# Multi-layer hybrid network: attention, state space, expert lookup, recurrence, MLPs

A Trainium2 kernel in raw Bass, and a series of changes to it. Each change is traced through the code, then its result is given.

The kernel keeps 256 tokens on chip and runs each engine's program in its own block, while the sync engine streams weight tiles into the four slots of `ring`. The tensor engine accumulates projections in PSUM banks 0 to 3 and runs numbered jobs in banks 4 to 7, with `job_made` and `job_taken` counts handing each bank to the vector or scalar engine and back. In the expert stage the pool engine gathers rows into eight `UV` buffers, and the vector and scalar engines exchange dot products and weights through `dot_ready` and `weight_ready`. Each MLP writes `RL` on the scalar engine and squares it into `HID` on the vector engine, with `pair_taken` and `hidden` counting the steps. The last attention layer adds a position bias from `BIAS` in PSUM, masks the logits, and takes a softmax with its maximum subtracted.

## The inputs

The reference program's inputs, by name, type and shape:

~~~text
x: float32 [1, 256, 1024]
c: float32 [1, 1024]
w_ada: float32 [1, 1024, 6144]
b_ada: float32 [1, 6144]
w_in: float32 [1, 1024, 10272]
conv_w: float32 [1, 4, 3072]
conv_b: float32 [1, 3072]
dt_bias: float32 [1, 32]
a_log: float32 [1, 32]
d_skip: float32 [1, 32]
ssd_norm_w: float32 [1, 2048]
lambda_q1: float32 [1, 64]
lambda_k1: float32 [1, 64]
lambda_q2: float32 [1, 64]
lambda_k2: float32 [1, 64]
da_subln_w: float32 [1, 128]
w_attn_branch: float32 [1, 1024, 1024]
w_ssd_branch: float32 [1, 2048, 1024]
w_out: float32 [1, 1024, 1024]
ln1_g: float32 [1, 1024]
ln1_b: float32 [1, 1024]
peer_w_query: float32 [1, 1024, 2048]
peer_sub_keys: float32 [1, 2, 128, 128]
peer_u: float32 [1, 16384, 1024]
peer_v: float32 [1, 16384, 1024]
ln2_g: float32 [1, 1024]
ln2_b: float32 [1, 1024]
norm_mix_g_2: float32 [2, 1024]
norm_mlp_g_2: float32 [2, 1024]
final_norm_g_2: float32 [1024]
rec_w_in_2: float32 [1, 1024, 2048]
rec_conv_w_2: float32 [1, 4, 1024]
rec_conv_b_2: float32 [1, 1024]
rec_w_a_2: float32 [1, 4, 256, 256]
rec_b_a_2: float32 [1, 1024]
rec_w_x_2: float32 [1, 4, 256, 256]
rec_b_x_2: float32 [1, 1024]
rec_lambda_2: float32 [1, 1024]
rec_w_out_2: float32 [1, 1024, 1024]
att_w_in_2: float32 [1, 1024, 1736]
att_kv_norm_g_2: float32 [1, 128]
att_w_uk_2: float32 [1, 16, 64, 128]
att_w_uv_2: float32 [1, 16, 128, 64]
att_w_o_2: float32 [1, 1024, 1024]
rel_bias_2: float32 [32, 16]
mlp_w_up_2: float32 [2, 1024, 4096]
mlp_w_down_2: float32 [2, 4096, 1024]
~~~

## The kernel

This version passes the check below. Parts that the changes do not touch are left out, as marked.

~~~python
import math
from contextlib import ExitStack
import concourse.bass as bass
import numpy as np
from concourse import mybir
F32 = mybir.dt.float32
U32 = mybir.dt.uint32
ALU = mybir.AluOpType
ACT = mybir.ActivationFunctionType
AX = mybir.AxisListType
P = 128
TOK = 256
TT = TOK // P
D = 1024
DC = D // P
COLS = 256
SLOTS = 4
TILE = DC * COLS
NEG = -3.0e38
FAR = 1.0e30
HEADS = 8
DA_SCALE = 64 ** -0.5
LAMBDA_INIT = 0.8 - 0.6 * math.exp(0.0)
SSD_HEADS = 32
GROUPS = 4
EPS = 1e-5
EPS_2 = 1e-6
ALPHA = 2.0 ** 0.25
TOPK = 16
EXPERTS = 128 * 128
RG_C = 8.0
H_ATT = 16
H_IDX = 8
ATT_SCALE = 64 ** -0.5
IDX_W_SCALE = (8 ** -0.5) * (64 ** -0.5)
KEEP = 64
BUCKETS = 32
WIDE = P + TOK
STREAM = [("q", 1, 4), ("k", 1, 4), ("v", 1, 4), ("xbc", 1, 12), ("z", 1, 8), ("g", 1, 8),
# ... lines 40 to 43 left out
def _number_tiles():
    tile, colt = 0, 0
    for name, groups, cols in STREAM:
        TILE0[name], COLT0[name] = tile, colt
        tile += groups * cols
        colt += 0 if name == "uk_uv" else cols
    return tile
N_TILES = _number_tiles()
PARAMS = [("b_ada", 48), ("conv_w", 96), ("conv_b", 24), ("ssd_norm_w", 16), ("d_skip", 16), ("subln", 1),
# ... lines 53 to 55 left out
ROWS = [("dt_bias", 32), ("a_log", 32), ("lambda_q1", 64), ("lambda_k1", 64), ("lambda_q2", 64), ("lambda_k2", 64)]
CONSTS = [("ident", P), ("ones", P), ("dist", WIDE), ("triu", TOK), ("iota", TOPK), ("flip", P)]
def offsets(table):
    at, out = 0, {}
    for name, n in table:
        out[name] = (at, at + n)
        at += n
    return out, at
# ... lines 64 to 99 left out
JOBS = plan_jobs()
def program(nc, io):
    PO, NPAR = offsets(PARAMS)
    RO, NROW = offsets(ROWS)
    CO, NCON = offsets(CONSTS)
    ctx = ExitStack()
    with ctx:
        def sb(name, shape, dt=F32):
            return ctx.enter_context(nc.sbuf_tensor(name, shape, dt))
        sems = {}
        def S(name):
            if name not in sems:
                sems[name] = ctx.enter_context(nc.semaphore(name))
            return sems[name]
        ring = sb("ring", [P, SLOTS, TILE])
        X = sb("X", [P, DC, TOK])
        H = sb("H", [P, DC, TOK])
        PROJ = sb("PROJ", [P, 72, TOK])
        V = sb("V", [P, TT, D])
        CONV = sb("CONV", [P, 24, TOK])
        AUX = sb("AUX", [P, 32, TOK])
        SCR = sb("SCR", [P, 3840])
# ... lines 122 to 128 left out
        RS = AUX[:, 31, :]
        PS = ctx.enter_context(nc.psum_tensor("PS", [P, 8, 512], F32))
        def pc(name, i=0, n=1):
            a = PO[name][0] + i
            return par[:, a:a + n]
        def row(name):
            return rows[:, RO[name][0]:RO[name][1]]
        def cst(name, a=0, b=None):
            return con[:, CO[name][0] + a:CO[name][1] if b is None else CO[name][0] + b]
        ident, ones = cst("ident"), cst("ones")
        def flat(ap):
            return ap.rearrange("p a b -> p (a b)")
        def over(ap, n):
            return ap.rearrange("p (o k) -> p o k", o=1).broadcast_to([P, n, ap.shape[1]])
        def each(ap, n):
            return ap.rearrange("p a (b o) -> p a b o", o=1).broadcast_to([P, ap.shape[1], ap.shape[2], n])
        Q, K, Z, XBC, G = (PROJ[:, a:b, :] for a, b in ((0, 8), (8, 16), (16, 32), (32, 56), (56, 72)))
        YA, MIX, YS = PROJ[:, 0:8, :], PROJ[:, 8:16, :], PROJ[:, 32:48, :]
        SC = [[SCR[:, (2 * b + j) * WIDE:(2 * b + j + 1) * WIDE] for j in range(2)] for b in range(2)]
        AM = [SCR[:, (4 + b) * WIDE:(5 + b) * WIDE] for b in range(2)]
        AT = [SCR[:, (6 + b) * WIDE:(7 + b) * WIDE] for b in range(2)]
        AB = [SCR[:, (8 + b) * WIDE:(9 + b) * WIDE] for b in range(2)]
        adaW = AUX[:, :, :].rearrange("p (s k) n -> p s k n", s=SLOTS)
        XDT = flat(AUX[:, 0:16, :]).rearrange("p (t n) -> p t n", t=TT)
        CB = flat(AUX[:, 16:22, :]).rearrange("p (g n) -> p g n", g=GROUPS)
        SEG = flat(AUX[:, 22:28, :]).rearrange("p (b n) -> p b n", n=WIDE)
        dt_, dtA, cum, dtx, dty, dtz, arow = (dts[:, i] for i in range(7))
        def bank(job):
            return PS[:, 4 + JOBS[job] % 4, :]
        def wait_made(e, job):
            n = JOBS[job]
            e.wait_ge(S(f"job_made{n % 4}"), n // 4 + 1)
        def made(ins, job):
            ins.then_inc(S(f"job_made{JOBS[job] % 4}"), 1)
        def wait_taken(e, job):
            n = JOBS[job]
            e.wait_ge(S(f"job_taken{n % 4}"), n // 4 + 1)
        def taken(ins, job):
            ins.then_inc(S(f"job_taken{JOBS[job] % 4}"), 1)
        def open_bank(e, job):
            n = JOBS[job]
            if n >= 4:
                e.wait_ge(S(f"job_taken{n % 4}"), n // 4)
            return PS[:, 4 + n % 4, :]
        def colt(name, t):
            return COLT0[name] + t
        def acc(n, c):
            return PS[:, 2 * (n % 2) + c, 0:TOK]
        def wait_column(e, name, t, groups=1):
            last = TILE0[name] + t * groups + groups - 1
            e.wait_ge(S(f"tile_used{last % SLOTS}"), last // SLOTS + 1)
        def evacuated(ins, name, t):
            ins.then_inc(S(f"pair_taken{colt(name, t) % 2}"), 1)
        def wait_evacuated(e, name, t):
            n = colt(name, t)
            e.wait_ge(S(f"pair_taken{n % 2}"), 2 * (n // 2 + 1))
# ... lines 185 to 188 left out
            def __init__(self, eng, name):
                self.eng, self.sem, self.n = eng, S(name), 0
            def did(self, ins):
                ins.then_inc(self.sem, 1)
                self.n += 1
            def settle(self):
                self.eng.wait_ge(self.sem, self.n)
        UV = [flat(AUX[:, 8 * i:8 * i + 8, :]) for i in range(4)] + \
             [flat(CONV[:, 8 * i:8 * i + 8, :]) for i in range(3)] + [flat(V[:, :, :])]
        NB = len(UV)
        BODY = 2 * NB
        SPT = HEADS * TOPK
        NIT = SPT // BODY
        H2T = flat(PROJ[:, 0:8, :]).rearrange("p (t n) -> p t n", t=TT)
        YF = flat(PROJ[:, 8:16, :]).rearrange("p (t n) -> p t n", t=TT)
        QT = PROJ[:, 16:32, :]
        SCO = flat(PROJ[:, 32:48, :]).rearrange("p (t c n) -> p t c n", t=TT, c=16)
        CAND = flat(PROJ[:, 48:64, :]).rearrange("p (t n) -> p t n", t=TT)
        HOT = flat(PROJ[:, 64:72, :])
        HOT2 = flat(PROJ[:, 16:24, :])
        TV = SCR[:, 0:512].rearrange("p (t c k) -> p t c k", t=TT, c=16)
        TI = SCR[:, 512:1024].bitcast(U32).rearrange("p (t c k) -> p t c k", t=TT, c=16)
        TIF = SCR[:, 1024:1536].rearrange("p (t c k) -> p t c k", t=TT, c=16)
        TS = SCR[:, 1536:1792].rearrange("p (t h k) -> p t h k", t=TT, h=HEADS)
        TP = SCR[:, 1792:2048].bitcast(U32).rearrange("p (t h k) -> p t h k", t=TT, h=HEADS)
        TB = SCR[:, 2048:2304].bitcast(U32)
        TAF = SCR[:, 2304:2560].rearrange("p (t h k) -> p t h k", t=TT, h=HEADS)
        TBF = SCR[:, 2560:2816].rearrange("p (t h k) -> p t h k", t=TT, h=HEADS)
        EA = SCR[:, 2816:3072].rearrange("p (t n) -> p t n", t=TT)
        EB = SCR[:, 3072:3328].rearrange("p (t n) -> p t n", t=TT)
        EIDX = SCR[:, 3328:3584].bitcast(U32).rearrange("p (t n) -> p t n", t=TT)
        GT = SCR[:, 3584:3840].rearrange("p (t h k) -> p t h k", t=TT, h=HEADS)
        GS_ = small[:, 128:144]
        G16 = small[:, 160:176]
        DOT = small[:, 176:192]
        GEL = small[:, 192:208]
        W16 = small[:, 208:224]
        PRODS = [flat(PROJ[:, 48 + 4 * i:52 + 4 * i, :]) for i in range(2)]
        GATE, XR, XCV, RR, II, AA, T1, YR = (PROJ[:, 8 * i:8 * i + 8, :] for i in range(8))
        RGW = flat(CONV[:, 0:16, :]).rearrange("p (g n i m) -> p g n i m", g=2, n=8, i=2)
        HID = PROJ[:, 0:32, :]
        RL = [PROJ[:, 32 + i, :] for i in range(8)]
        SQ2 = PROJ[:, 64:72, :]
        BIAS = flat(CONV[:, :, :]).rearrange("p (h n) -> p h n", h=H_ATT)
        QT2, QI, KI, CR, CN = PROJ[:, 0:8, :], PROJ[:, 8:12, :], PROJ[:, 12, :], PROJ[:, 13, :], PROJ[:, 14, :]
        CTOK = PROJ[:, 15, :].rearrange("p (t c) -> p t c", t=TT)
        QLAT = PROJ[:, 16:32, :]
        w8 = flat(PROJ[:, 32:56, :]).rearrange("p (n k) -> p n k", k=WIDE)
        SCW, TMP, TMP2, MSK = w8[:, 0, :], w8[:, 1, :], w8[:, 2, :], w8[:, 3, :]
        PR = [w8[:, 4 + i, :] for i in range(4)]
        PT = [w8[:, 8 + i, :] for i in range(2)]
        OL = [w8[:, 10 + i, 0:TOK] for i in range(4)]
        OT = PROJ[:, 56:64, :]
        WI = small[:, 0:16].rearrange("p (t h) -> p t h", t=TT)
        BVS = AUX[0:16, 0:2, :].rearrange("p a b -> p (a b)")
        WWI = flat(AUX[:, 2:4, :])[:, 0:64].rearrange("p (k h) -> p k h", k=DC)
        SELH = flat(AUX[:, 4:6, :])[0:BUCKETS, 0:WIDE]
        RELB = flat(AUX[:, 6:8, :])[0:BUCKETS, 0:H_ATT]
        SK = flat(AUX[:, 28:30, :])[:, 0:2 * P].rearrange("p (j k) -> p j k", j=2)
        RGC = small[:, 16:32]
        MX, SM = small[:, 32:64], small[:, 64:96]
        def SQA(h):
            return PROJ[:, 8 + h, :]
        ukuv = ring[:, (TILE0["uk_uv"]) % SLOTS, :]
        UK = ukuv[:, 0:1024].rearrange("p (g c) -> p g c", g=8)
        UVV = ukuv[:, 1024:2048].rearrange("p (h v) -> p h v", h=H_ATT)
        block = ctx.enter_context(nc.Block())
        @block.sync
        def _(sp):
            def load(i, s):
                sp.dma_start(ring[:, s, :], io["stream"][SLOTS * i + s]).then_inc(S(f"tile_landed{s}"), 16)
            sp.dma_start(par[:, :], io["par"]).then_inc(S("params_landed"), 16)
            sp.dma_start(con[:, :], io["con"]).then_inc(S("params_landed"), 16)
            sp.dma_start(X[:, :, :], io["xT"]).then_inc(S("x_landed"), 16)
# ... lines 263 to 274 left out
        def _(pe):
            def tile_wait(name, i):
                t = TILE0[name] + i
                pe.wait_ge(S(f"tile_landed{t % SLOTS}"), 16 * (t // SLOTS + 1))
                return ring[:, t % SLOTS, :].rearrange("p (k n) -> p k n", k=DC)
            def tile_done(ins, name, i):
                ins.then_inc(S(f"tile_used{(TILE0[name] + i) % SLOTS}"), 1)
# ... lines 282 to 292 left out
            def sum_chunks(job, src, n, width=TOK):
                o = open_bank(pe, job)
                for k in range(n):
                    mm = pe.matmul(o[:, 0:width], ones, src[:, k, :], start=(k == 0), stop=(k == n - 1))
                made(mm, job)
# ... lines 298 to 318 left out
            def scores(h):
                for j in range(2):
                    o = open_bank(pe, ("s", h, j))
                    q, k = Q[64 * j:64 * j + 64, h, :], K[64 * j:64 * j + 64, h, :]
                    pe.matmul(o[:, 0:P], q[:, 0:P], k[:, 0:P], start=True, stop=True)
                    mm = pe.matmul(o[:, P:WIDE], q[:, P:TOK], k[:, :], start=True, stop=True)
                    made(mm, ("s", h, j))
            def attend_transpose(h):
                o = open_bank(pe, ("t", h))
                pe.wait_ge(S("da_diff"), h + 1)
                a = AM[h % 2]
                pe.transpose(o[:, 0:P], a[:, 0:P], ident)
                pe.transpose(o[:, P:2 * P], a[:, P:2 * P], ident)
                made(pe.transpose(o[:, 2 * P:3 * P], a[:, 2 * P:3 * P], ident), ("t", h))
            def attend(h):
                o = open_bank(pe, ("o", h))
                wait_taken(pe, ("t", h))
                at = AT[h % 2]
                pe.matmul(o[:, 0:TOK], V[:, 0, h * P:(h + 1) * P], at[:, 0:TOK], start=True, stop=False)
                made(pe.matmul(o[:, P:TOK], V[:, 1, h * P:(h + 1) * P], at[:, TOK:WIDE], start=False, stop=True), ("o", h))
# ... lines 339 to 390 left out
            def cum_row(h):
                o = open_bank(pe, ("cr", h))
                pe.matmul(o[:, 0:TOK], dtA[:, 0, h:h + 1].broadcast_to([P, P]), cst("triu"), start=True, stop=False)
                made(pe.matmul(o[:, P:TOK], dtA[:, 1, h:h + 1].broadcast_to([P, P]), cst("triu", 0, P),
                               start=False, stop=True), ("cr", h))
# ... lines 396 to 438 left out
            def key_scores(t):
                wait_evacuated(pe, "query", t)
                for c in (2 * t, 2 * t + 1):
                    o = open_bank(pe, ("sc", c))
                    for u in range(TT):
                        mm = pe.matmul(o[:, u * P:(u + 1) * P], QT[:, c, u * P:(u + 1) * P], SK[:, c % 2, :],
                                       start=True, stop=True)
                    made(mm, ("sc", c))
# ... lines 447 to 451 left out
            key_scores(7)
            pe.wait_ge(S("uv_used7"), 2 * 2 * NIT)
            for i in range(4):
                o = open_bank(pe, ("yt", i))
                for c in range(2):
                    for t in range(TT):
                        mm = pe.transpose(o[:, c * TOK + t * P:c * TOK + (t + 1) * P],
                                          YF[:, t, (2 * i + c) * P:(2 * i + c + 1) * P], ident)
                made(mm, ("yt", i))
            for i in range(4):
                wait_taken(pe, ("yt", i))
# ... lines 463 to 465 left out
            def rms(job, k):
                pe.wait_ge(S("rms_square"), k)
                sum_chunks(job, SQ2, DC)
# ... lines 469 to 474 left out
            for c in range(DC):
                o = open_bank(pe, ("rg", c))
                n, oc = c // 2, c % 2
                for g in range(2):
                    for k in range(2):
                        mm = pe.matmul(o[:, g * TOK:(g + 1) * TOK], RGW[:, g, 2 * n + k, oc, :], XCV[:, 2 * n + k, :],
                                       start=(k == 0), stop=(k == 1))
                made(mm, ("rg", c))
            pe.wait_ge(S("yr_ready"), 1)
            for t in range(4):
                project("rec_out", t, YR)
            def mlp(layer):
                up, down = f"up{layer}", f"down{layer}"
                n0, t0 = COLT0[up], TILE0[up]
                with pe.Fori(0, 4) as i:
                    for s in range(4):
                        n = n0 + s
                        pe.wait_ge(S(f"pair_taken{n % 2}"), 2 * (n // 2) + i * 4)
                        pe.wait_ge(S(f"tile_landed{(t0 + s) % SLOTS}"), 16 * ((t0 + s) // SLOTS + 1) + i * 16)
                        w = ring[:, (t0 + s) % SLOTS, :].rearrange("p (k n) -> p k n", k=DC)
                        for c in range(2):
                            for k in range(DC):
                                mm = pe.matmul(acc(n, c), w[:, k, c * P:(c + 1) * P], H[:, k, :],
                                               start=(k == 0), stop=(k == DC - 1))
                        mm.then_inc(S(f"tile_used{(t0 + s) % SLOTS}"), 1)
                pe.wait_ge(S("hidden"), 32 * (layer + 1))
                n0, t0 = COLT0[down], TILE0[down]
                with pe.Fori(0, 2) as i:
                    for half in range(2):
                        n = n0 + half
                        pe.wait_ge(S(f"pair_taken{n % 2}"), 2 * (n // 2) + i * 2)
                        for g in range(4):
                            s = t0 + 4 * half + g
                            pe.wait_ge(S(f"tile_landed{s % SLOTS}"), 16 * (s // SLOTS + 1) + i * 32)
                            w = ring[:, s % SLOTS, :].rearrange("p (k n) -> p k n", k=DC)
                            for c in range(2):
                                for k in range(DC):
                                    mm = pe.matmul(acc(n, c), w[:, k, c * P:(c + 1) * P], HID[:, g * DC + k, :],
                                                   start=(g == 0 and k == 0), stop=(g == 3 and k == DC - 1))
                            mm.then_inc(S(f"tile_used{s % SLOTS}"), 1)
# ... lines 515 to 518 left out
            pe.wait_ge(S("bias_consts_landed"), 48)
            made(pe.matmul(o[0:16, 0:WIDE], RELB, SELH, start=True, stop=True), "bv")
            rms("rms_mix1", 3)
            pe.wait_ge(S("h_ready"), 5 * DC)
# ... lines 523 to 525 left out
            for t in range(TT):
                for k in range(DC):
                    mm = pe.matmul(o[:, 8 * t:8 * t + 8], H[:, k, t * P:(t + 1) * P], WWI[:, k, :],
                                   start=(k == 0), stop=(k == DC - 1))
            made(mm, "wi")
            o = open_bank(pe, "rms_c")
            pe.wait_ge(S("c_square"), 1)
            made(pe.matmul(o[:, 0:TOK], ones, TMP[:, 0:TOK], start=True, stop=True), "rms_c")
            o = open_bank(pe, "ctok")
            pe.wait_ge(S("cn_ready"), 1)
            pe.transpose(o[:, 0:P], CN[:, 0:P], ident)
            made(pe.transpose(o[:, P:TOK], CN[:, P:TOK], ident), "ctok")
            wait_evacuated(pe, "att_in", 6)
            for h in range(H_IDX):
                o = open_bank(pe, ("dot", h))
                a, b = 64 * (h % 2), 64 * (h % 2) + 64
                pe.matmul(o[:, 0:P], QI[a:b, h // 2, 0:P], KI[a:b, 0:P], start=True, stop=True)
                made(pe.matmul(o[:, P:WIDE], QI[a:b, h // 2, P:TOK], KI[a:b, :], start=True, stop=True), ("dot", h))
            s = TILE0["uk_uv"]
            pe.wait_ge(S(f"tile_landed{s % SLOTS}"), 16 * (s // SLOTS + 1))
            for h in range(H_ATT):
                o = open_bank(pe, ("ql", h))
                a, b = 64 * (h % 2), 64 * (h % 2) + 64
                made(pe.matmul(o[:, 0:TOK], UK[a:b, h // 2, :], QT2[a:b, h // 2, :], start=True, stop=True), ("ql", h))
            def logits(h):
                o = open_bank(pe, ("lg", h))
                if h == 0:
                    pe.wait_ge(S("bias_landed"), 32)
                    for i in range(12, 16):
                        wait_taken(pe, ("ql", i))
                pe.matmul(o[:, 0:WIDE], cst("flip"), BIAS[:, h, :], start=True, stop=False)
                pe.matmul(o[:, 0:P], QLAT[:, h, 0:P], CN[:, 0:P], start=False, stop=False)
                made(pe.matmul(o[:, P:WIDE], QLAT[:, h, P:TOK], CN, start=False, stop=True), ("lg", h))
            logits(0)
            logits(1)
            for h in range(H_ATT):
                if h + 2 < H_ATT:
                    logits(h + 2)
                o = open_bank(pe, ("pt", h))
                pe.wait_ge(S("p_ready"), h + 1)
                p = PR[h % 4]
                pe.transpose(o[:, 0:P], p[:, 0:P], ident)
                pe.transpose(o[:, P:2 * P], p[:, P:2 * P], ident)
                made(pe.transpose(o[:, 2 * P:3 * P], p[:, 2 * P:3 * P], ident), ("pt", h))
                o = open_bank(pe, ("ol", h))
                wait_taken(pe, ("pt", h))
                pt = PT[h % 2]
                pe.matmul(o[:, 0:TOK], CTOK[:, 0, :], pt[:, 0:TOK], start=True, stop=False)
                made(pe.matmul(o[:, P:TOK], CTOK[:, 1, :], pt[:, TOK:WIDE], start=False, stop=True), ("ol", h))
                if h % 2 == 1:
                    o = open_bank(pe, ("ot", h // 2))
                    for e in range(2):
                        wait_taken(pe, ("ol", h - 1 + e))
                        mm = pe.matmul(o[64 * e:64 * e + 64, 0:TOK], UVV[:, h - 1 + e, :], OL[(h - 1 + e) % 4],
                                       start=True, stop=True)
                    if h < H_ATT - 1:
                        made(mm, ("ot", h // 2))
                    else:
                        made(mm, ("ot", h // 2))
                        pe.wait_ge(S(f"job_made{JOBS[('ot', 7)] % 4}"), JOBS[("ot", 7)] // 4 + 1)
                        pe.sem_inc(S(f"tile_used{TILE0['uk_uv'] % SLOTS}"), 1)
# ... lines 587 to 595 left out
        def _(pool):
            pool.wait_ge(S("params_landed"), 32)
            for h in range(HEADS):
                slope = 2.0 ** (-8.0 * (h + 1) / HEADS)
                if h >= 2:
                    wait_taken(pool, ("s", h - 2, 1))
                pool.tensor_scalar(AB[h % 2], cst("dist"), -slope / DA_SCALE, 1.0, ALU.mult, ALU.mult)\
                    .then_inc(S("da_bias"), 1)
            pool.wait_ge(S("experts_ready"), 1)
            for n in range(TT * SPT):
                b = n % NB
                if n >= NB:
                    pool.wait_ge(S(f"uv_used{b}"), n // NB)
                pool.indirect_dma_start(
                    out=UV[b], out_offset=None, in_=io["peer_uv"],
# ... lines 611 to 613 left out
        def _(act):
            st = Steps(act, "act_step")
            def on(*a, **k):
                st.did(act.activation(*a, **k))
# ... lines 618 to 621 left out
            act.wait_ge(S("params_landed"), 32)
            act.activation(small[:, 240:248], pc("c", 0, 8), ACT.Silu).then_inc(S("c_ready"), 1)
            def ada_load(i):
                for s in range(SLOTS):
                    act.wait_ge(S("ada_tiles"), (i - 1) * 4 * DC + 4 * (DC - 1) + s + 1)
                    act.dma_start(flat(adaW[:, s]), io["ada"][4 * i + s]).then_inc(S(f"ada_landed{s}"), 16)
            ada_load(1)
            ada_load(2)
            act.wait_ge(S("h_ready"), DC)
            act.activation(X[:, :, :], X[:, :, :], ACT.Copy, scale=ALPHA).then_inc(S("x_scaled"), 1)
            act.wait_ge(S("lam_dots"), 2)
            act.activation(small[:, 18:20], small[:, 16:18], ACT.Exp).then_inc(S("lam_exp"), 1)
            def copy_out(name, t, dst):
                n = colt(name, t)
                wait_column(act, name, t)
                for c in range(2):
                    evacuated(act.activation(dst(c), acc(n, c), ACT.Copy), name, t)
# ... lines 639 to 644 left out
            def da_exp(h):
                act.wait_ge(S("da_negmax"), h + 1)
                for j in range(2):
                    for t in range(TT):
                        k = 2 * j + t
                        s = SC[h % 2][j][:, 0:P] if t == 0 else SC[h % 2][j][:, P:WIDE]
                        act.activation(s, s, ACT.Exp, bias=small[:, 8 * (h % 2) + k:8 * (h % 2) + k + 1],
                                       accum_out=small[:, 8 * (h % 2) + 4 + k:8 * (h % 2) + 5 + k]).then_inc(S("da_exp"), 1)
            rest = [("xbc", t) for t in range(12)] + [("z", t) for t in range(8)] + [("g", t) for t in range(8)]
            dest = {"xbc": XBC, "z": Z, "g": G}
# ... lines 655 to 692 left out
            def norm_help(k):
                wait_taken(act, f"mean{k}")
                act.activation(PROJ[:, 48:56, :], H[:, :, :], ACT.Square).then_inc(S("ln_square"), 1)
                act.wait_ge(S("ln_inv"), k)
                act.activation(RS[:, :], RS[:, :], ACT.Sqrt).then_inc(S("ln_rstd"), 1)
# ... lines 698 to 700 left out
            act.wait_ge(S("h_ready"), 2 * DC)
            act.activation(X[:, :, :], X[:, :, :], ACT.Copy, scale=ALPHA).then_inc(S("x_scaled"), 1)
            for i in range(4):
                wait_made(act, ("h2", i))
                t, q = i // 2, i % 2
                taken(act.activation(H2T[:, t, 512 * q:512 * q + 512], bank(("h2", i)), ACT.Copy), ("h2", i))
            def score_out(t):
                for c in (2 * t, 2 * t + 1):
                    wait_made(act, ("sc", c))
                    taken(act.activation(SCO[:, :, c, :], bank(("sc", c))[:, 0:TOK].rearrange("p (t n) -> p t n", t=TT),
                                         ACT.Copy), ("sc", c))
            for t in range(8):
                copy_out("query", t, lambda c: QT[:, 2 * t + c, :])
                if t:
                    score_out(t - 1)
            score_out(7)
            act.wait_ge(S("top_shifted"), 1)
            act.activation(GT[:, :, :, :].rearrange("p t h k -> p (t h k)"), EA[:, :, :].rearrange("p t n -> p (t n)"),
                           ACT.Exp).then_inc(S("top_exp"), 1)
            for tt in range(TT):
                with act.Fori(0, NIT) as i:
                    for k in range(BODY):
                        n = tt * SPT + k
                        act.wait_ge(S("dot_ready"), n + 1 + i * BODY)
                        act.activation(GEL[:, k:k + 1], DOT[:, k:k + 1], ACT.Gelu).then_inc(S("gelu_ready"), 1)
                        act.wait_ge(S("gelu_ready"), n + 1 + i * BODY)
                        act.activation(W16[:, k:k + 1], GEL[:, k:k + 1], ACT.Copy, scale=G16[:, k:k + 1])\
                            .then_inc(S("weight_ready"), 1)
            for b in range(NB):
                act.wait_ge(S(f"uv_used{b}"), 2 * 2 * NIT)
            act.dma_start(flat(CONV[:, 0:16, :]), io["rgw"]).then_inc(S("rgw_landed"), 16)
            act.dma_start(WWI[:, :, :], io["wwi"]).then_inc(S("bias_consts_landed"), 16)
# ... lines 733 to 735 left out
            def rms_help(k, last=None):
                if last:
                    wait_evacuated(act, last, 2)
                    wait_evacuated(act, last, 3)
                else:
                    act.wait_ge(S("x_ready"), DC)
                act.activation(SQ2[:, :, :], X[:, :, :], ACT.Square).then_inc(S("rms_square"), 1)
                act.wait_ge(S("rms_inv"), k)
                act.activation(RS[:, :], RS[:, :], ACT.Sqrt).then_inc(S("rms_rstd"), 1)
# ... lines 745 to 765 left out
            act.activation(T1[:, :, :], T1[:, :, :], ACT.Sqrt, scale=-1.0).then_inc(S("u_root"), 1)
            rms_help(2, "rec_out")
            def mlp(layer):
                up = f"up{layer}"
                n0, t0 = COLT0[up], TILE0[up]
                with act.Fori(0, 4) as i:
                    for s in range(4):
                        act.wait_ge(S(f"tile_used{(t0 + s) % SLOTS}"), (t0 + s) // SLOTS + 1 + i)
                        for c in range(2):
                            act.wait_ge(S("hidden"), 32 * layer + i * 8)
                            act.activation(RL[2 * s + c], acc(n0 + s, c), ACT.Relu)\
                                .then_inc(S(f"pair_taken{(n0 + s) % 2}"), 1)
            mlp(0)
            wait_made(act, "bv")
            taken(act.activation(BVS[:, 0:WIDE], bank("bv")[0:16, 0:WIDE], ACT.Copy), "bv")
            wait_taken(act, "bv")
            act.dma_start(io["bv"], BVS[:, 0:WIDE]).then_inc(S("bv_stored"), 16)
            act.wait_ge(S("bv_stored"), 16)
            bv = io["bv"]
            for q, a, b in ((0, 0, P), (1, P, WIDE)):
                src = bass.AP(tensor=bv.tensor, offset=bv.offset + P - P * q, ap=[[1, P], [WIDE, H_ATT], [1, b - a]])
                act.dma_start(BIAS[:, :, a:b], src).then_inc(S("bias_landed"), 16)
            rms_help(3, "down0")
            for t in range(4):
# ... lines 790 to 797 left out
            wait_made(act, "ctok")
            taken(act.activation(CTOK[:, :, :], bank("ctok")[:, 0:TOK].rearrange("p (t c) -> p t c", t=TT), ACT.Copy), "ctok")
            for h in range(H_ATT):
                wait_made(act, ("ql", h))
                taken(act.activation(QLAT[:, h, :], bank(("ql", h))[:, 0:TOK], ACT.Copy, scale=ATT_SCALE), ("ql", h))
            def att_exp(h):
                act.wait_ge(S("lg_negmax"), h + 1)
                for t in range(TT):
                    p = PR[h % 4][:, 0:P] if t == 0 else PR[h % 4][:, P:WIDE]
                    k = 2 * (h % 4) + t
                    act.activation(p, p, ACT.Exp, bias=MX[:, k:k + 1], accum_out=SM[:, k:k + 1]).then_inc(S("lg_exp"), 1)
            att_exp(0)
            for h in range(H_ATT):
                if h + 1 < H_ATT:
                    att_exp(h + 1)
                wait_made(act, ("pt", h))
                taken(act.activation(PT[h % 2], bank(("pt", h))[:, 0:WIDE], ACT.Copy), ("pt", h))
                wait_made(act, ("ol", h))
                taken(act.activation(OL[h % 4], bank(("ol", h))[:, 0:TOK], ACT.Copy), ("ol", h))
                if h % 2 == 1:
                    wait_made(act, ("ot", h // 2))
                    taken(act.activation(OT[:, h // 2, :], bank(("ot", h // 2))[:, 0:TOK], ACT.Copy), ("ot", h // 2))
            rms_help(4, "att_out")
            mlp(1)
            rms_help(5, "down1")
        @block.vector
        def _(dve):
            st = Steps(dve, "dve_step")
            did, settle = st.did, st.settle
            cc = small[:, 240:248]
            def ada(i, base):
                for s in range(SLOTS):
# ... lines 830 to 969 left out
            def segment(h):
                wait_made(dve, ("cr", h))
                b = bank(("cr", h))
                if h >= 4:
                    wait_made(dve, ("y", (h - 4) // 2))
                did(dve.tensor_scalar(SEG[:, h % 4, 0:TOK], b[:, 0:TOK], cum[:, 0, h:h + 1], 0.0, ALU.subtract, ALU.min))
                taken(dve.tensor_scalar(SEG[:, h % 4, TOK:WIDE], b[:, P:TOK], cum[:, 1, h:h + 1], 0.0,
                                        ALU.subtract, ALU.min), ("cr", h))
            def weigh(h):
                dve.wait_ge(S("decay_ready"), h + 1)
                dve.tensor_tensor(SEG[:, h % 4, :], SEG[:, h % 4, :], CB[:, h // 8, :], ALU.mult).then_inc(S("ssd_w"), 1)
            def gate_out(pair):
                wait_made(dve, ("y", pair))
                taken(dve.scalar_tensor_tensor(YS[:, pair, :], CONV[:, pair, :], pc("d_skip", pair), bank(("y", pair))[:, 0:TOK],
                                               ALU.mult, ALU.add), ("y", pair))
                wait_taken(dve, ("y", pair))
                if pair == 0:
                    dve.wait_ge(S("z_ready"), 1)
                dve.tensor_tensor(YS[:, pair, :], YS[:, pair, :], Z[:, pair, :], ALU.mult).then_inc(S("ys_gated"), 1)
# ... lines 989 to 1088 left out
            settle()
            iota = cst("iota").rearrange("p (o q k) -> p o q k", o=1, q=1).broadcast_to([P, HEADS, TOPK, TOPK])
            for t in range(TT):
                f = TIF[:, t].rearrange("p (h j) k -> p h j k", j=2)
# ... lines 1093 to 1116 left out
            settle()
            for i in range(4):
                wait_taken(dve, ("h2", i))
            gflat = GT.rearrange("p t h k -> p t (h k)")
            for tt in range(TT):
                with dve.Fori(0, NIT) as i:
                    n0 = tt * SPT
                    def add_value(k):
                        b = k % NB
                        dve.wait_ge(S("weight_ready"), n0 + k + 1 + i * BODY)
                        pb, use = ((k - 1) % NB, tt * 2 * NIT + (k - 1) // NB + 1) if k else (NB - 1, tt * 2 * NIT)
                        dve.wait_ge(S(f"uv_used{pb}"), use + i * 2)
                        dve.scalar_tensor_tensor(YF[:, tt, :], UV[b][:, D:2 * D], W16[:, k:k + 1], YF[:, tt, :],
                                                 ALU.mult, ALU.add).then_inc(S(f"uv_used{b}"), 1)
                    dve.wait_ge(S("weight_ready"), n0 + i * BODY)
                    dve.tensor_copy(G16, gflat[:, tt, bass.ds(i * BODY, BODY)]).then_inc(S("slot_gates"), 1)
                    dve.wait_ge(S("slot_gates"), tt * NIT + 1 + i)
                    for k in range(BODY):
                        b, use = k % NB, tt * 2 * NIT + k // NB + 1
                        dve.wait_ge(S(f"uv_landed{b}"), 16 * use + i * 32)
                        dve.wait_ge(S("dot_ready"), n0 + k + i * BODY)
                        dve.tensor_tensor_reduce(PRODS[k % 2], UV[b][:, 0:D], H2T[:, tt, :], 1.0, 0.0, ALU.mult, ALU.add,
                                                 DOT[:, k:k + 1]).then_inc(S("dot_ready"), 1)
                        if k:
                            add_value(k - 1)
                    add_value(BODY - 1)
            dve.wait_ge(S("x_scaled"), 2)
            for i in range(4):
                wait_made(dve, ("yt", i))
                for c in range(2):
# ... lines 1147 to 1149 left out
                    if c:
                        taken(ins, ("yt", i))
                    else:
                        did(ins)
            settle()
# ... lines 1155 to 1158 left out
            def rms_norm(job, i, g, g0, out_sem="h_ready"):
                wait_made(dve, job)
                taken(dve.tensor_scalar(RS[:, :], bank(job)[:, 0:TOK], 1.0 / D, EPS_2, ALU.mult, ALU.add), job)
                wait_taken(dve, job)
                dve.reciprocal(RS[:, :], RS[:, :]).then_inc(S("rms_inv"), 1)
                dve.wait_ge(S("rms_rstd"), i)
                for c in range(DC):
                    dve.scalar_tensor_tensor(H[:, c, :], X[:, c, :], pc(g, g0 + c), RS[:, :], ALU.mult, ALU.mult)\
                        .then_inc(S(out_sem), 1)
            dve.scalar_tensor_tensor(RGC[:, 0:8], pc("rec_lambda", 0, 8), -1.0, pc("rec_lambda", 0, 8), ALU.mult, ALU.min).then_inc(S("lam_negabs"), 1)
            did(dve.tensor_scalar(small[:, 232:240], pc("rec_lambda", 0, 8), 0.0, None, ALU.min))
            dve.wait_ge(S("lam_ln"), 1)
            settle()
            did(dve.scalar_tensor_tensor(RGC[:, 0:8], RGC[:, 0:8], -1.0, small[:, 232:240], ALU.mult, ALU.add))
            settle()
            did(dve.tensor_scalar(RGC[:, 0:8], RGC[:, 0:8], RG_C, None, ALU.mult))
# ... lines 1175 to 1195 left out
            def residual(name):
                for t in range(4):
                    n = colt(name, t)
                    wait_column(dve, name, t)
                    for c in range(2):
                        k = 2 * t + c
                        evacuated(dve.tensor_tensor(X[:, k, :], acc(n, c), X[:, k, :], ALU.add), name, t)
                wait_evacuated(dve, name, 2)
                wait_evacuated(dve, name, 3)
            def mlp(layer):
                up, down = f"up{layer}", f"down{layer}"
                n0 = COLT0[up]
                with dve.Fori(0, 4) as i:
                    for s in range(4):
                        n = n0 + s
                        for c in range(2):
                            dve.wait_ge(S(f"pair_taken{n % 2}"), 2 * (n // 2) + c + 1 + i * 4)
                            r = RL[2 * s + c]
                            dve.tensor_tensor(HID[:, bass.ds(8 * i + (2 * s + c), 1), :].rearrange("p o n -> p (o n)"), r, r,
                                              ALU.mult).then_inc(S("hidden"), 1)
                n0, t0 = COLT0[down], TILE0[down]
                with dve.Fori(0, 2) as i:
                    for half in range(2):
                        n = n0 + half
                        s = t0 + 4 * half + 3
                        dve.wait_ge(S(f"tile_used{s % SLOTS}"), s // SLOTS + 1 + i * 2)
                        for c in range(2):
                            x = X[:, bass.ds(4 * i + (2 * half + c), 1), :].rearrange("p o n -> p (o n)")
                            dve.tensor_tensor(x, acc(n, c), x, ALU.add).then_inc(S(f"pair_taken{n % 2}"), 1)
                wait_evacuated(dve, down, 2)
                wait_evacuated(dve, down, 3)
            residual("rec_out")
            rms_norm("rms_mlp0", 2, "mlp_g", 0)
            mlp(0)
            rms_norm("rms_mix1", 3, "mix_g", 8)
            wait_made(dve, "wi")
            taken(dve.tensor_scalar(WI[:, :, :], bank("wi")[:, 0:16].rearrange("p (t h) -> p t h", t=TT), IDX_W_SCALE, None,
                                    ALU.mult), "wi")
            wait_made(dve, "rms_c")
            taken(dve.tensor_scalar(RS[:, :], bank("rms_c")[:, 0:TOK], 1.0 / P, EPS_2, ALU.mult, ALU.add), "rms_c")
            wait_taken(dve, "rms_c")
            dve.reciprocal(RS[:, :], RS[:, :]).then_inc(S("c_inv"), 1)
            dve.wait_ge(S("c_rstd"), 1)
            dve.scalar_tensor_tensor(CN, CR, pc("kv_g"), RS[:, :], ALU.mult, ALU.mult).then_inc(S("cn_ready"), 1)
            halves = ((0, P), (P, WIDE))
            for h in range(H_IDX):
                wait_made(dve, ("dot", h))
                b = bank(("dot", h))
                dst = SCW if h == 0 else (TMP, TMP2)[h % 2]
                did(dve.tensor_scalar(dst[:, 0:P], b[:, 0:P], 0.0, WI[:, 0, h:h + 1], ALU.max, ALU.mult))
                taken(dve.tensor_scalar(dst[:, P:WIDE], b[:, P:WIDE], 0.0, WI[:, 1, h:h + 1], ALU.max, ALU.mult), ("dot", h))
                wait_taken(dve, ("dot", h))
                settle()
                if h:
                    did(dve.tensor_tensor(SCW, SCW, dst, ALU.add))
                    settle()
            did(dve.tensor_scalar(MSK, cst("dist"), 0.5 * FAR, None, ALU.is_lt))
            settle()
            did(dve.tensor_scalar(TMP, MSK, -1.0, FAR, ALU.add, ALU.mult))
# ... lines 1255 to 1262 left out
                for x, y in halves:
                    did(dve.match_replace(SCW[:, x:y], MX[:, 8 * (x > 0):8 * (x > 0) + 8], SCW[:, x:y], NEG))
                settle()
            did(dve.tensor_scalar(SCW, SCW, NEG, None, ALU.is_equal))
            settle()
            did(dve.tensor_tensor(MSK, MSK, SCW, ALU.mult))
            settle()
            did(dve.tensor_scalar(MSK, MSK, -1.0, FAR, ALU.add, ALU.mult))
            settle()
            def logit(h):
                wait_made(dve, ("lg", h))
                p = PR[h % 4]
                if h >= 4:
                    wait_made(dve, ("pt", h - 4))
                b = bank(("lg", h))
                m = MX[:, 2 * (h % 4):2 * (h % 4) + 2]
                did(dve.tensor_tensor_reduce(p[:, 0:P], b[:, 0:P], MSK[:, 0:P], 1.0, NEG, ALU.add, ALU.max, m[:, 0:1]))
                taken(dve.tensor_tensor_reduce(p[:, P:WIDE], b[:, P:WIDE], MSK[:, P:WIDE], 1.0, NEG, ALU.add, ALU.max,
                                               m[:, 1:2]), ("lg", h))
                wait_taken(dve, ("lg", h))
                dve.tensor_scalar(m, m, -1.0, None, ALU.mult).then_inc(S("lg_negmax"), 1)
            logit(0)
# ... lines 1285 to 1299 left out
def lay_out(np_, inputs):
    a = {k: np_.asarray(v) for k, v in inputs.items()}
    def tiles(w):
        i, o = w.shape
        return w.reshape(i // D, DC, P, o // COLS, COLS).transpose(3, 0, 2, 1, 4).reshape(-1, P, TILE)
    def cols(v):
        return v.reshape(-1, P).T
# ... lines 1307 to 1313 left out
    parts = [q, k, v, xbc, z, g, a["w_attn_branch"][0], a["w_ssd_branch"][0], a["w_out"][0], a["peer_w_query"][0],
             a["rec_w_in_2"][0], a["rec_w_out_2"][0], a["mlp_w_up_2"][0], a["mlp_w_down_2"][0], att_cols, None,
             a["att_w_o_2"][0], a["mlp_w_up_2"][1], a["mlp_w_down_2"][1]]
    stream = np_.concatenate([tiles(w) if w is not None else np_.concatenate([uk, uv], axis=1)[None] for w in parts])
    f = np_.float32
    p_, m_ = np_.arange(P), np_.arange(TOK)
    def dist(q0, n):
        d = (q0 + p_[:, None] - np_.arange(n)[None, :]).astype(f)
        return np_.where(d >= 0, d, f(FAR)).astype(f)
    con = np_.concatenate([np_.eye(P, dtype=f), np_.ones((P, P), f), dist(0, P), dist(P, TOK),
                           (p_[:, None] <= m_[None, :]).astype(f), np_.tile(np_.arange(TOPK, dtype=f), (P, 1)),
# ... lines 1325 to 1334 left out
    return {
# ... lines 1336 to 1338 left out
        "rows": np_.tile(rows, (P, 1)),
# ... lines 1340 to 1349 left out
def kernel(**inputs):
# ... lines 1351 to 1356 left out
    for name, a in lay_out(_np, inputs).items():
        a = _np.ascontiguousarray(a)
        arrays[f"in_{name}_dram"] = a
        io[name] = nc.dram_tensor(f"in_{name}_dram", a.shape, _mybir.dt.from_np(a.dtype), kind="ExternalInput").ap()
    io["bv"] = nc.dram_tensor("bias_by_distance", (H_ATT, WIDE), F32, kind="Internal").ap()
    io["outT"] = nc.dram_tensor("out_0_dram", (P, DC, TOK), F32, kind="ExternalOutput").ap()
# ... lines 1363 to 1367 left out
~~~

## The check

Each version is built for the chip and then run in the instruction-level simulator with its race detector on. The run must end, and the outputs must be finite and agree with the reference within bounds. A version can fail by a data race (a PSUM bank conflict among them), a semaphore race, a deadlock, NaN or inf, wrong values, a read of memory that it has not written, or a refusal by the build. The simulator fills memory that was never written with NaN and refuses most reads of bytes that still belong to an earlier tile.

## Change 1, to the kernel above

~~~diff
--- before.py
+++ after.py
@@ -550,12 +550,10 @@
             def logits(h):
                 o = open_bank(pe, ("lg", h))
                 if h == 0:
-                    pe.wait_ge(S("bias_landed"), 32)
                     for i in range(12, 16):
                         wait_taken(pe, ("ql", i))
-                pe.matmul(o[:, 0:WIDE], cst("flip"), BIAS[:, h, :], start=True, stop=False)
-                pe.matmul(o[:, 0:P], QLAT[:, h, 0:P], CN[:, 0:P], start=False, stop=False)
-                made(pe.matmul(o[:, P:WIDE], QLAT[:, h, P:TOK], CN, start=False, stop=True), ("lg", h))
+                pe.matmul(o[:, 0:P], QLAT[:, h, 0:P], CN[:, 0:P], start=True, stop=True)
+                made(pe.matmul(o[:, P:WIDE], QLAT[:, h, P:TOK], CN, start=True, stop=True), ("lg", h))
             logits(0)
             logits(1)
             for h in range(H_ATT):
~~~

The change drops from `logits` the wait on `bias_landed` and the matmul of `cst("flip")` with `BIAS`, and starts and stops each `QLAT`-by-`CN` matmul on its own. Two things are to be checked: whether each ("lg", h) bank still holds every term the reference's logits contain, and whether columns 0:P keep their values through the second matmul with `start=True` in that bank.

In the kernel three matmuls fill a ("lg", h) bank: `cst("flip")` with `BIAS[:, h, :]` over 384 columns, then `QLAT` with `CN` over 0:128 and over 128:384. Two remain, and `logit` adds only `MSK`, so the bias term is gone. The two outputs are disjoint. The Trainium skill ("PSUM — Partial Sum Buffer") states that a starting matmul clears the bank's written bits, not its data; nothing accumulates on 0:P afterwards, so those columns keep their values.

The scalar engine still issues two loads of `BIAS`, each with `.then_inc(S("bias_landed"), 16)`, and goes on to `rms_help(3, "down0")`. The deleted `pe.wait_ge(S("bias_landed"), 32)` was what put an engine after those 32 increments.

Now both loads finish on their own, and the program ends with no engine ordered after either: a semaphore race. The detector meets it in the run, before outputs are compared, so the lost term is a second fault. The unordered increments alone would change no value that this kernel computes, since `logits` no longer reads `BIAS`.

Verdict: it fails with a semaphore race.

Result: the version failed with a semaphore race.

~~~text
SemaphoreRace: The program ends on core 0 but no engine of the core is ordered after these semaphore increments. Wait for each on core 0 before the program ends (a plain Pool drain also waits for Pool's own DMAs):
  semaphore $202 bias_landed: Activation (I-5094) (incremented it to 16), Activation (I-5095) (incremented it to 32)
~~~

## Change 2, to the kernel above

~~~diff
--- before.py
+++ after.py
@@ -497,7 +497,7 @@
                                 mm = pe.matmul(acc(n, c), w[:, k, c * P:(c + 1) * P], H[:, k, :],
                                                start=(k == 0), stop=(k == DC - 1))
                         mm.then_inc(S(f"tile_used{(t0 + s) % SLOTS}"), 1)
-                pe.wait_ge(S("hidden"), 32 * (layer + 1))
+                pe.wait_ge(S("hidden"), 32 * (layer + 1) + 1)
                 n0, t0 = COLT0[down], TILE0[down]
                 with pe.Fori(0, 2) as i:
                     for half in range(2):
@@ -717,6 +717,7 @@
             act.wait_ge(S("top_shifted"), 1)
             act.activation(GT[:, :, :, :].rearrange("p t h k -> p (t h k)"), EA[:, :, :].rearrange("p t n -> p (t n)"),
                            ACT.Exp).then_inc(S("top_exp"), 1)
+            act.activation(GEL[:, 0:1], par[:, 0:1], ACT.Copy).then_inc(S("weight_ready"), 1)
             for tt in range(TT):
                 with act.Fori(0, NIT) as i:
                     for k in range(BODY):
@@ -772,7 +773,7 @@
                     for s in range(4):
                         act.wait_ge(S(f"tile_used{(t0 + s) % SLOTS}"), (t0 + s) // SLOTS + 1 + i)
                         for c in range(2):
-                            act.wait_ge(S("hidden"), 32 * layer + i * 8)
+                            act.wait_ge(S("hidden"), 32 * layer + 1 + i * 8)
                             act.activation(RL[2 * s + c], acc(n0 + s, c), ACT.Relu)\
                                 .then_inc(S(f"pair_taken{(n0 + s) % 2}"), 1)
             mlp(0)
@@ -1123,18 +1124,19 @@
                     n0 = tt * SPT
                     def add_value(k):
                         b = k % NB
-                        dve.wait_ge(S("weight_ready"), n0 + k + 1 + i * BODY)
-                        pb, use = ((k - 1) % NB, tt * 2 * NIT + (k - 1) // NB + 1) if k else (NB - 1, tt * 2 * NIT)
-                        dve.wait_ge(S(f"uv_used{pb}"), use + i * 2)
+                        dve.wait_ge(S("weight_ready"), n0 + k + 2 + i * BODY)
+                        if k:
+                            dve.wait_ge(S(f"uv_used{(k - 1) % NB}"), tt * 2 * NIT + (k - 1) // NB + 1 + i * 2)
                         dve.scalar_tensor_tensor(YF[:, tt, :], UV[b][:, D:2 * D], W16[:, k:k + 1], YF[:, tt, :],
                                                  ALU.mult, ALU.add).then_inc(S(f"uv_used{b}"), 1)
-                    dve.wait_ge(S("weight_ready"), n0 + i * BODY)
+                    dve.wait_ge(S("weight_ready"), n0 + 1 + i * BODY)
                     dve.tensor_copy(G16, gflat[:, tt, bass.ds(i * BODY, BODY)]).then_inc(S("slot_gates"), 1)
                     dve.wait_ge(S("slot_gates"), tt * NIT + 1 + i)
                     for k in range(BODY):
                         b, use = k % NB, tt * 2 * NIT + k // NB + 1
                         dve.wait_ge(S(f"uv_landed{b}"), 16 * use + i * 32)
-                        dve.wait_ge(S("dot_ready"), n0 + k + i * BODY)
+                        if k:
+                            dve.wait_ge(S("dot_ready"), n0 + k + i * BODY)
                         dve.tensor_tensor_reduce(PRODS[k % 2], UV[b][:, 0:D], H2T[:, tt, :], 1.0, 0.0, ALU.mult, ALU.add,
                                                  DOT[:, k:k + 1]).then_inc(S("dot_ready"), 1)
                         if k:
@@ -1225,6 +1227,7 @@
                 wait_evacuated(dve, down, 2)
                 wait_evacuated(dve, down, 3)
             residual("rec_out")
+            dve.memset(small[:, 224:225], 0.0).then_inc(S("hidden"), 1)
             rms_norm("rms_mlp0", 2, "mlp_g", 0)
             mlp(0)
             rms_norm("rms_mix1", 3, "mix_g", 8)
~~~

The change adds one early increment to `weight_ready` and one to `hidden`, raises their waits by one, and drops the `uv_used` and `dot_ready` waits at `k == 0`. Two things are to be checked: whether every waiter on `weight_ready` and `hidden` counts the extra increment, and whether the first `YF` and `PRODS` writes of each iteration stay ordered after the previous iteration's.

`weight_ready` gets 1 from the copy into `GEL[:, 0:1]`, so after slot n it stands at n + 2. `add_value(k)` handles slot n0 + k + 16i and waits for n0 + k + 2 + 16i; the `G16` copy waits for n0 + 1 + 16i. `hidden` gets 1 from the `memset`, ahead of the first `mlp`, then 8 per trip. The scalar engine waits for 32 * layer + 1 + 8i, and the tensor engine for 33 and 65. Each threshold includes the extra one.

At k == 0 the wait before the `G16` copy means the previous slot's weight is done. The scalar engine began that slot only once `dot_ready` had reached n0 + 16i, so every earlier `PRODS` write is complete.

For `YF`, `add_value(15)` of the previous trip is followed on the vector queue by the `G16` copy. The loop then waits for that copy's `slot_gates` increment, and two reductions come before `add_value(0)`. The Trainium skill ("VectorE: DVE Perf Modes") states that a semaphore removes the stale read between vector instructions, and the `G16` copy whose increment is waited for comes after `add_value(15)` on the vector queue, so `add_value(0)` follows the earlier `YF` write.

Verdict: it passes the check.

Result: the version passed the check.

## Change 3, on top of change 2

~~~diff
--- before.py
+++ after.py
@@ -1135,8 +1135,7 @@
                     for k in range(BODY):
                         b, use = k % NB, tt * 2 * NIT + k // NB + 1
                         dve.wait_ge(S(f"uv_landed{b}"), 16 * use + i * 32)
-                        if k:
-                            dve.wait_ge(S("dot_ready"), n0 + k + i * BODY)
+                        dve.wait_ge(S("dot_ready"), n0 + k + i * BODY)
                         dve.tensor_tensor_reduce(PRODS[k % 2], UV[b][:, 0:D], H2T[:, tt, :], 1.0, 0.0, ALU.mult, ALU.add,
                                                  DOT[:, k:k + 1]).then_inc(S("dot_ready"), 1)
                         if k:
~~~

The change makes the vector engine's wait on `dot_ready` in the expert loop unconditional, so that it also runs at `k == 0`. Two things are to be checked: whether `dot_ready` reaches `n0 + i * BODY` from increments issued before that wait in every iteration, and whether `add_value(0)` is ordered after the previous iteration's last write of `YF`.

Each trip issues 16 `tensor_tensor_reduce` instructions, and each adds 1 to `dot_ready`. With `SPT` = 128 and `BODY` = 16, tt * 128 + 16i of them stand before the wait at k == 0 of trip i, which is exactly `n0 + i * BODY`. In the very first trip the threshold is 0. In later trips the trip's opening wait on `weight_ready` has already passed n0 + 1 + 16i: the one early increment and n0 + 16i weights. The scalar engine makes the weight of slot n only after `dot_ready` reaches n + 1, so the count is there and the wait cannot block.

The last `YF` write of a trip is `add_value(15)`. Next on the vector queue, which is strictly in order, comes the `G16` copy. The vector engine then waits for that copy's own increment of `slot_gates`, `tt * NIT + 1 + i`. Two reductions follow before `add_value(0)` of the new trip, and the second waits for the first. With those waits, the new `YF` write is ordered after the old one.

Verdict: it passes the check.

Result: the version passed the check.

## Change 4, to the kernel above

~~~diff
--- before.py
+++ after.py
@@ -219,6 +219,7 @@
         EIDX = SCR[:, 3328:3584].bitcast(U32).rearrange("p (t n) -> p t n", t=TT)
         GT = SCR[:, 3584:3840].rearrange("p (t h k) -> p t h k", t=TT, h=HEADS)
         GS_ = small[:, 128:144]
+        IDX = small[:, 144:160].bitcast(U32)
         G16 = small[:, 160:176]
         DOT = small[:, 176:192]
         GEL = small[:, 192:208]
@@ -1269,6 +1270,7 @@
             settle()
             did(dve.tensor_scalar(MSK, MSK, -1.0, FAR, ALU.add, ALU.mult))
             settle()
+            dve.wait_ge(S("bias_landed"), 32)
             def logit(h):
                 wait_made(dve, ("lg", h))
                 p = PR[h % 4]
~~~

The change defines `IDX`, a `U32` view of `small[:, 144:160]`, and makes the vector engine wait for `bias_landed` to reach 32 before the first `logit`. Two things are to be checked: whether both `BIAS` loads can complete without any vector work that comes after the new wait, and whether the `IDX` definition leaves the other views of `small` undisturbed.

The scalar engine issues both `BIAS` loads after `act.wait_ge(S("bv_stored"), 16)`. That store needs the tensor engine's "bv" matmul, placed ahead of its `rms("rms_mix1", 3)`, and the copy into `BVS`, placed right after the scalar engine's `mlp(0)`. The loads stand ahead of `rms_help(3, "down0")` in the scalar program, and `rms_norm("rms_mix1", 3, "mix_g", 8)` waits for that call's `rms_rstd` increment. The vector engine passes that `rms_norm` well before the new wait, so both loads are already issued when it gets there.

They bring 16 + 16 = 32. The next vector line is `wait_made(dve, ("lg", h))` for h = 0, whose job the tensor engine starts only after its own wait for 32 on `bias_landed`. The new wait asks for nothing that the following one did not need, so no circle can form.

`IDX` covers columns 144 to 159 of `small`, between `GS_` at 128:144 and `G16` at 160:176. Float32 and `U32` are both four bytes, and a slice with `bitcast` issues no instruction. The neighbouring views keep their bytes.

Verdict: it passes the check.

Result: the version passed the check.
